# A change to a kernel

A Trainium2 kernel in raw Bass. Each change is traced through the code before it is run; then its result is given, and at the end why.

## The inputs

From the reference program:

~~~python
D_MODEL = 1024
BATCH = 1
SEQ = 256
DEPTH = 2
N_EVEN = (DEPTH + 1) // 2
N_ODD = DEPTH // 2
CHUNK = 64
CONV_K = 4
LN_EPS = 1e-5
NORM_EPS = 1e-6
RET_H = 4
RET_DK = D_MODEL // 8
RET_DV = D_MODEL // 4
ROPE_BASE = 10000.0
ML_H = 4
ML_DK = D_MODEL // 8
ML_DV = D_MODEL // 4
GLA_H = 4
GLA_DK = D_MODEL // 8
GLA_DV = D_MODEL // 4
GLA_RANK = 16
GLA_TAU = 16.0
SSD_HEADDIM = 64
SSD_DINNER = D_MODEL
SSD_H = SSD_DINNER // SSD_HEADDIM
SSD_GROUPS = 4
SSD_HPG = SSD_H // SSD_GROUPS
SSD_N = 128
N_EXPERTS = 16
N_EXPERT_GROUPS = 4
EXPERTS_PER_GROUP = N_EXPERTS // N_EXPERT_GROUPS
TOP_K = 2
GROUP_SCORE_TOPK = 2
D_FF = D_MODEL // 2
DEEPNORM_ALPHA = (2.0 * DEPTH) ** 0.25
DEEPNORM_BETA = (8.0 * DEPTH) ** -0.25
RET_SPLITS = (RET_H * RET_DK, RET_H * RET_DK, RET_H * RET_DV, RET_H * RET_DV)
ML_SPLITS = (ML_H * ML_DK, ML_H * ML_DK, ML_H * ML_DV, ML_H * ML_DV, ML_H, ML_H)
P_AB = sum(RET_SPLITS) + sum(ML_SPLITS)
MIX_AB = RET_H * RET_DV + ML_H * ML_DV
~~~

The reference program's inputs, by name, type and shape:

~~~text
x: float32 [1, 256, 1024]
positions: int32 [1, 256]
w_in_ab: float32 [1, 1024, 6152]
ret_norm_g: float32 [1, 1024]
ml_conv_w: float32 [1, 4, 1024]
ml_conv_b: float32 [1, 1024]
ml_b_i: float32 [1, 4]
ml_b_f: float32 [1, 4]
ml_norm_g: float32 [1, 1024]
w_out_ab: float32 [1, 2048, 1024]
w_in_cd: float32 [1, 1024, 6176]
gla_w_alpha: float32 [1, 16, 512]
gla_b_alpha: float32 [1, 512]
gla_norm_g: float32 [1, 1024]
ssd_conv_w: float32 [1, 4, 2048]
ssd_conv_b: float32 [1, 2048]
ssd_dt_bias: float32 [1, 16]
ssd_a_log: float32 [1, 16]
ssd_d: float32 [1, 16]
ssd_norm_g: float32 [1, 1024]
w_out_cd: float32 [1, 2048, 1024]
w_router: float32 [1024, 16]
b_router: float32 [16]
moe_w_gate: float32 [2, 16, 1024, 512]
moe_w_up: float32 [2, 16, 1024, 512]
moe_w_down: float32 [2, 16, 512, 1024]
ln_mix_g: float32 [2, 1024]
ln_mix_b: float32 [2, 1024]
ln_ffn_g: float32 [2, 1024]
ln_ffn_b: float32 [2, 1024]
~~~

## The kernel

This version passes the check below. Parts that the changes do not touch are left out, as marked.

~~~python
from contextlib import ExitStack
import numpy as np
import concourse.bass as bass
from concourse import mybir
F32 = mybir.dt.float32
I32 = mybir.dt.int32
ALU = mybir.AluOpType
ACT = mybir.ActivationFunctionType
AX = mybir.AxisListType
P = 128
SEQ = 256
TB = SEQ // P
D = 1024
KC = D // P
UNIT = 512
HEADS = 4
DK = 128
DV = 256
FF = 512
# ... lines 20 to 24 left out
GLA_RANK = 16
MIX = 2048
CAUSAL = SEQ + P
# ... lines 28 to 32 left out
GLA_BLOCK = 32
GLA_MID = 15
GLA_CAP = float(np.exp(35.0))
RING = 6
# ... lines 37 to 50 left out
C_ID, C_FREQ, C_CAP = 0, 128, 129
# ... lines 52 to 55 left out
C_ALL = C_RES + P
# ... lines 57 to 65 left out
    half = np.arange(P) % (DK // 2)
# ... lines 67 to 85 left out
MOE_UNITS = 3 * EXPERTS
ROWS_AB = dict(norm=0, conv_w=16, conv_b=48, ln_g=56, ln_b=64, n=72)
ROWS_CD = dict(norm=0, conv_w=16, conv_b=80, b_alpha=96, n=100)
def build(nc, a, out):
    with ExitStack() as ctx:
# ... lines 91 to 95 left out
        bank = [ctx.enter_context(nc.psum_tensor(f"bank{i}", [P, 512], F32)) for i in range(8)]
        ring = sb("ring", [P, RING, KC * UNIT])
        consts = sb("consts", [P, C_ALL])
        h = sb("h", [P, TB, D])
        hT = sb("hT", [P, KC, SEQ])
        feat = sb("feat", [P, 24, SEQ])
        tok = sb("tok", [P, 4, TB, D])
        yT = sb("yT", [P, MIX // P, SEQ])
# ... lines 104 to 106 left out
        cols_cd = sb("cols_cd", [P, ROWS_CD["n"]])
        tail_ab = sb("tail_ab", [P, KC, SLOTS])
        tail_cd = sb("tail_cd", [P, KC, SLOTS])
        w_alpha = sb("w_alpha", [GLA_RANK, HEADS * DK])
# ... lines 111 to 122 left out
        spare = sb("spare", [P, KC * FF // 2])
        ml_den = sb("ml_den", [P, 2, TB])
        prob = spare[:, 0:2 * CAUSAL].rearrange("p (r n) -> p r n", n=CAUSAL)
        gate_row = spare[0:16, 2 * CAUSAL:2 * CAUSAL + 5 * SEQ].rearrange("p (r n) -> p r n", n=SEQ)
# ... lines 127 to 159 left out
        by_chunk = lambda x, n: x.rearrange("p a t -> p (a t)").rearrange("p (k n) -> p k n", n=n)
        token_mix = [by_chunk(yT[:, r:r + 2, :], P) for r in (8, 10, 14, 12)]
# ... lines 162 to 174 stand in the diff
        xg = (feat[:, 0:8, :], hT)
        sil = flat(feat[:, 8:10, :])
        hid = flat(feat[:, 10:12, :])
# ... lines 178 to 202 left out
        ready = [sem(f"bank{i}_ready") for i in range(8)]
        stored = [sem(f"bank{i}_stored") for i in range(8)]
# ... lines 205 to 224 left out
        h_ready = sem("h_ready")
# ... lines 226 to 237 left out
        gate_ok = sem("gate_ok")
# ... lines 239 to 258 left out
        tokens_mixed = sem("tokens_mixed")
# ... lines 260 to 262 left out
        product_done = sem("product_done")
        first_copied = sem("first_copied")
        copied = sem("copied")
        combined = sem("combined")
        activated = sem("activated")
# ... lines 268 to 287 left out
            def claim(self, eng, i, b, k):
                if k:
                    eng.wait_ge(self.stored[b], i * MORE_USES[b] + k)
        uses = [0] * 8
        plan = {}
        fast = {}
        behind = {}
# ... lines 295 to 300 left out
        def fast_job(name):
            plan[name] = {b: uses[b] for b in range(4)}
            fast[name] = len(fast)
            for b in range(4):
                fast_uses[b] = len(fast)
        flip = [0]
        mores = [More(layer) for layer in range(2)]
        def pair_job(name):
            job(name, *((0, 1), (2, 3))[flip[0] % 2])
            flip[0] += 1
# ... lines 311 to 350 left out
        for hd in range(2):
            job(f"s_ret{hd}", 4 + hd % 2)
        job("fix", 5)
        for hd in range(2):
            job(f"y_ret{hd}", 6 + hd % 2)
        for hd in range(2, 4):
            job(f"s_ret{hd}", 4 + hd % 2)
        for hd in range(2, 4):
# ... lines 359 to 361 left out
        for hd in range(2):
            job(f"s_ml{hd}", 4 + hd % 2)
        for hd in range(2):
            job(f"y_ml{hd}", 6 + hd % 2)
        for hd in range(2, 4):
            job(f"s_ml{hd}", 4 + hd % 2)
        for hd in range(2, 4):
# ... lines 369 to 375 left out
        for n in range(2):
            pair_job(f"cd{n}")
        job("cd_sum", 4)
        job("alpha_in", 5)
# ... lines 380 to 403 stand in the diff
            job(f"y_ssd{g}", 6 + g % 2)
# ... lines 405 to 407 left out
        def first_of(name):
            return min(plan[name])
        def wait_ready(eng, name, b):
            eng.wait_ge(ready[b], plan[name][b] + 1)
        def wait_stored(eng, name, b):
            eng.wait_ge(stored[b], plan[name][b] + 1)
        def unit_no(layer, n):
            return layer * (LAYER_UNITS + MOE_UNITS) + n
# ... lines 416 to 418 left out
        def freed(n, half=1):
# ... lines 420 to 467 left out
        second_list = [
# ... lines 469 to 471 left out
            (w_alpha[:, :], a["gla_w_alpha"][0]),
            (ssd_par[:, 0:1], a["ssd_dt_bias"].rearrange("o n -> n o")),
# ... lines 474 to 480 stand in the diff
            return bank[part or (0, 3)[fast[name] % 2]][:, 0:SEQ]
# ... lines 482 to 484 left out
        def place(name, t, c):
# ... lines 486 to 499 stand in the diff
            def load(par, count):
                for dst, src in par:
                    sp.dma_start(dst, src).then_inc(count, 16)
            sp.dma_start(consts[:, 0:C_CAP], a["consts"][:, 0:C_CAP]).then_inc(ident_in, 16)
            for b in range(TB):
                sp.dma_start(h[:, b, :], a["x"][0, b * P:(b + 1) * P, :]).then_inc(x_in[b], 16)
            def stream(n, dst, src):
                if n >= RING:
                    sp.wait_ge(*freed(n - RING))
                half = dst.shape[1] // 2
                sp.dma_start(dst[:, 0:half, :], src[:, 0:half, :]).then_inc(ring_full[n % RING], 16)
# ... lines 511 to 513 left out
            for layer, (units, w_out) in enumerate(((AB_UNITS, "w_out_ab"), (CD_UNITS, "w_out_cd"))):
# ... lines 515 to 534 left out
                def stream_two(n, k, src, half, es=range(2)):
                    rows = slice(half * k // 2, (half + 1) * k // 2)
# ... lines 537 to 553 left out
                def stream_quarters():
                    n = n0 + 6
                    for q in range(4):
# ... lines 557 to 560 left out
                        rows = slice(2 * q, 2 * q + 2)
# ... lines 562 to 564 left out
                def fetch_early(j, half):
                    unit = src_of_early[j]
# ... lines 567 to 628 left out
        def _(pool):
# ... lines 630 to 634 left out
            def mix_weights(name):
                unit, w = fast[name], unit_weights(name)
                pool.wait_ge(weights_mixed, 3 * unit + 1)
                nc.gpsimd.tensor_tensor(w[:, 0:4, SEQ:], w[:, 0:4, SEQ:], w[:, 0:4, 0:SEQ], ALU.subtract) \
                    .then_inc(pool_mixed, 1)
# ... lines 640 to 643 left out
            for n, (g, b, l) in enumerate(lns):
# ... lines 645 to 647 left out
                elif n == 3:
                    wait_ready(pool, f"up1_{EARLY_PAIR // 2}{EARLY_PAIR % 2}", 3)
# ... lines 650 to 665 stand in the diff
            pool.wait_ge(ln_in, 128)
# ... lines 667 to 672 left out
        def _(pe):
# ... lines 674 to 682 stand in the diff
                for t in range(TB):
# ... lines 684 to 702 left out
            def feature_unit(name, n, columns, qs=range(2), lead=None):
# ... lines 704 to 717 left out
            def token_unit(name, n, ts=range(TB), ks=range(KC)):
                unit_in(n)
                w = ring[:, n % RING, :].rearrange("p (k n) -> p k n", k=KC)
                for t in ts:
                    b = list(plan[name])[t]
                    for k in ks:
                        if k == 0:
                            claim(name, b)
                        if t == 0 and k == KC // 2:
                            rest_in(n)
                        last = mm(bank[b][:, :], hT[:, k, t * P:(t + 1) * P], w[:, k, :], k == 0, k == KC - 1)
                        if k == KC - 1:
                            last.then_inc(ready[b], 1)
            def product(name, part, x, y, first):
# ... lines 732 to 745 left out
            def weight_block(n, kh, c):
                return ring[:, n % RING, :].rearrange("p (k n) -> p k n", k=KC)[:, 4 * kh:4 * kh + 4,
                                                                               c * SEQ:(c + 1) * SEQ]
            def first_product(name, n):
                b = (0, 3)[fast[name] % 2]
                if plan[name][b]:
                    pe.wait_ge(stored[b], plan[name][b])
                if fast[name] > 1:
                    pe.wait_ge(copied, 3 * (fast[name] - 1))
                unit_in(n)
                product(name, 0, token_block(0, 0), weight_block(n, 0, 0), True).then_inc(first_done, 1)
            def other_products(name, n, fill=None, gap=None):
                unit, sums = fast[name], mixes(name)
# ... lines 759 to 761 left out
                if unit:
                    pe.wait_ge(combined, 3 * unit - 2)
                product(name, 1, token_block(0, 1), weight_block(n, 1, 0), True).then_inc(product_done, 1)
# ... lines 765 to 786 stand in the diff
            plain = lambda w, k, m: w[:, k, m * P:(m + 1) * P]
            pairs = lambda w, k, m: w[:, k, (m // 2) * SEQ + m % 2:(m // 2 + 1) * SEQ:2]
            def weights_out(layer, u, t, ks=range(4), halves=range(2), done=False):
# ... lines 790 to 1234 left out
            def more_experts(layer, it, i):
                w = mores[layer]
                n0 = unit_no(layer, LAYER_UNITS)
                def weights(pair, j, k):
                    n = n0 + j
                    pe.wait_ge(w.full[n % RING], it * 32 + 16 * (pair + 1))
                    unit = ring[:, n % RING, :].rearrange("p (k n) -> p k n", k=k)
# ... lines 1242 to 1253 left out
                for pair in range(2):
                    rows = lambda k, e: slots_of(xg[0][:, k, :], pair, e)
# ... lines 1256 to 1309 left out
            def turned_half(k):
                if k % 4 == 0:
                    for t in range(TB):
                        wait_stored(pe, f"ffn_turn{t}", list(plan[f"ffn_turn{t}"])[k // 4])
            feature_unit("cd0", unit_no(1, 0), plain, lead=turned_half)
# ... lines 1315 to 1341 stand in the diff
                pe.wait_ge(kscale, hd + 1)
                mm(bank[b][:, P:SEQ], k_far[:, hd % 2, :], dec[:, hd, SEQ:])
                for i in range(SEQ // GLA_BLOCK):
                    j, c = i // 4, i * GLA_BLOCK
                    last = mm(bank[b][:, j * P + c:j * P + c + GLA_BLOCK], k_blocks[:, i, :],
                              feat[:, hd, c:c + GLA_BLOCK])
                last.then_inc(ready[b], 1)
            def y_gla(hd):
# ... lines 1350 to 1377 stand in the diff
            feature_unit("cd8", unit_no(1, 8), plain)
            for u in (6, 7):
                for bb in plan[f"cd{u}"]:
                    wait_stored(pe, f"cd{u}", bb)
# ... lines 1382 to 1389 left out
            def s_ssd(g):
                b = first_of(f"s_ssd{g}")
                claim(f"s_ssd{g}", b)
                if g == 0:
                    for u in (8, 9):
                        for bb in plan[f"cd{u}"]:
                            wait_stored(pe, f"cd{u}", bb)
                score_group(b, feat[:, 16 + g, :], feat[:, 20 + g, :], full).then_inc(ready[b], 1)
            def y_ssd(g):
# ... lines 1399 to 1418 left out
            def sq_ssd(g):
                b = first_of(f"sq_ssd{g}")
                claim(f"sq_ssd{g}", b)
                pe.wait_ge(sq_ready, 2 * g + 2)
# ... lines 1423 to 1438 stand in the diff
            weights_out(1, 1, 0)
            y_ssd(3)
# ... lines 1441 to 1464 left out
        def _(act):
# ... lines 1466 to 1472 left out
            def fn(o, i, f, **kw):
                return nc.scalar.activation(o, i, f, **kw)
# ... lines 1475 to 1481 left out
            def token_unit(name, f, ts=range(TB)):
                i, half = tok_sets[name]
                for t in ts:
                    b = list(plan[name])[t]
                    wait_ready(act, name, b)
                    fn(tok[:, i, t, half * 512:(half + 1) * 512], bank[b][:, :], f).then_inc(stored[b], 1)
            def first_copy(name):
                act.wait_ge(first_done, fast[name] + 1)
                if name == "ab8":
                    act.wait_ge(weights_mixed, 3 * fast["ab7"] + 3)
                fn(place(name, 0, 0), held_part(name, 0), ACT.Copy).then_inc(first_copied, 1)
            def sum_copy(name, *which):
                for i in which:
                    act.wait_ge(product_done, 5 * fast[name] + (2, 3, 4)[i])
                    fn(place(name, *((1, 0), (1, 1), (0, 1))[i]), held_part(name, 0), ACT.Copy).then_inc(copied, 1)
            def activate(name, f):
                i, half = tok_sets[name]
                for t in range(TB):
                    wait_unit(act, name, t)
                    x = tok[:, i, t, half * 512:(half + 1) * 512]
                    fn(x, x, f).then_inc(activated, 1)
# ... lines 1503 to 1522 left out
            def y_turns(layer, cols, parts):
                for n in parts:
                    b = list(plan[f"yturn{layer}_{n}"])[1]
                    wait_ready(act, f"yturn{layer}_{n}", b)
                    for k in range(2):
# ... lines 1528 to 1535 stand in the diff
                       scale=cols[:, w0 + tile0 + m:w0 + tile0 + m + 1],
                       bias=cols[:, b0 + tile0 + m:b0 + tile0 + m + 1]).then_inc(conv_first, 1)
                    act.wait_ge(conv_sum, n_done + m + 1)
                    ins = fn(feat[:, first + m, :], feat[:, first + m, :], ACT.Silu)
                    if m % 2:
                        ins.then_inc(stored[b], 1)
# ... lines 1542 to 1710 left out
            for t in range(TB):
                b = list(plan[f"ffn_turn{t}"])[1]
                wait_ready(act, f"ffn_turn{t}", b)
# ... lines 1714 to 1716 left out
                             scale=cols_ab[:, g:g + 1], bias=cols_ab[:, c:c + 1])
# ... lines 1718 to 1728 stand in the diff
            fn(flat(gtmp), flat(gtmp), ACT.Ln, bias=1.0).then_inc(gate_b, 1)
            def gla_head(hd):
                act.wait_ge(dec_arg, hd + 1)
                fn(dec[:, hd, 0:SEQ], dec[:, hd, 0:SEQ], ACT.Exp, scale=1.0 / GLA_TAU).then_inc(dec_done, 1)
                fn(dec[:, hd, SEQ:], bcum[:, hd, P:], ACT.Exp, scale=1.0 / GLA_TAU,
# ... lines 1734 to 1757 stand in the diff
            conv_unit("cd7", 12, cols_cd, ROWS_CD["conv_w"] + 48, ROWS_CD["conv_b"], 4, 12)
            y_turns(1, cols_cd, (0, 1))
            def ssd_exps(g):
                for r in range(4):
# ... lines 1762 to 1771 stand in the diff
                    fn(yT[:, KC + 2 * g + c, :], feat[:, KC + 2 * g + c, :], ACT.Square).then_inc(sq_ready, 1)
            def norm_rows(g):
# ... lines 1774 to 1780 left out
# ... lines 1781 to 1789 stand in the diff
# ... lines 1790 to 1799 left out
        def _(dve):
# ... lines 1801 to 1848 left out
# ... lines 1849 to 1865 stand in the diff
                    dve.wait_ge(product_done, 5 * unit - 2)
                V.tensor_tensor(sums[1], w[:, 4:8, SEQ:], w[:, 0:4, SEQ:], ALU.subtract).then_inc(weights_mixed, 1)
                dve.wait_ge(weights_mixed, 3 * unit + 1)
                V.tensor_tensor(sums[0], sums[1], w[:, 0:4, 0:SEQ], ALU.add).then_inc(weights_mixed, 1)
            def mix_last(name):
                unit, w, sums = fast[name], unit_weights(name), mixes(name)
                dve.wait_ge(product_done, 5 * unit + 1)
                dve.wait_ge(weights_mixed, 3 * unit + 2)
                V.tensor_tensor(w[:, 4:8, 0:SEQ], w[:, 4:8, 0:SEQ], sums[0], ALU.subtract).then_inc(weights_mixed, 1)
            def blend(name, *which):
                unit = fast[name]
                for i in which:
                    dve.wait_ge(product_done, 5 * unit + (1, 3, 5)[i])
                    if i == 0:
                        dve.wait_ge(first_copied, unit + 1)
                    else:
                        dve.wait_ge(copied, 3 * unit + (2 if i == 1 else 1))
                    o = place(name, *((0, 0), (1, 1), (1, 0))[i])
                    V.tensor_tensor(o, o, held_part(name, 1 if i == 0 else 2), ALU.add).then_inc(combined, 1)
# ... lines 1885 to 1902 left out
            for (dst, n), b in zip(((cols_ab, ROWS_AB["n"]), (cols_cd, ROWS_CD["n"])), plan["params"]):
                wait_ready(dve, "params", b)
# ... lines 1905 to 1914 stand in the diff
            G = gate_row[0:HEADS, :, :]
            link(V.tensor_scalar(G[:, 0, :], bank[b0][0:HEADS, SEQ:512], ml_bias[:, 1:2], None, ALU.add))
            V.tensor_scalar(G[:, 2, :], bank[b0][0:HEADS, 0:SEQ], ml_bias[:, 0:1], None, ALU.add) \
                .then_inc(stored[b0], 1)
# ... lines 1919 to 1934 left out
            b0 = first_of("gate_cols")
# ... lines 1936 to 1983 left out
            def logits_fixed():
                b0 = first_of("fix")
# ... lines 1986 to 2040 left out
            def raw_taps(first, raw0, ms, n_done):
                for i, m in enumerate(ms):
                    dve.wait_ge(conv_first, n_done + i + 1)
                    for back in (1, 2, 3):
                        o = feat[:, first + m, back:SEQ]
                        c = ROWS_AB["conv_w"] + (3 - back) * 8 + raw0 + m
# ... lines 2047 to 2054 stand in the diff
                        o = feat[:, first + m, back:SEQ]
                        c = w0 + (3 - back) * n_tiles + tile0 + m
                        ins = V.scalar_tensor_tensor(
                            out=o, in0=bank[b][:, (m % 2) * SEQ:(m % 2 + 1) * SEQ - back],
                            scalar=cols[:, c:c + 1], in1=o, op0=ALU.mult, op1=ALU.add)
                        link(ins) if back < 3 else ins.then_inc(conv_sum, 1)
# ... lines 2061 to 2333 left out
            def unit_norm(t):
                b = 4 + 2 * t
                V.tensor_scalar(h[:, t, 0:512], bank[b][:, :], mv[:, t, 0:1], rstd[:, t:t + 1],
                                ALU.subtract, ALU.mult).then_inc(stored[b], 1)
# ... lines 2338 to 2343 left out
            unit_norm(1)
# ... lines 2345 to 2350 stand in the diff
                    for b in plan[f"ffn_turn{t}"]:
                        wait_ready(dve, f"ffn_turn{t}", b)
# ... lines 2353 to 2355 left out
                    V.tensor_tensor(h[:, t, :], h[:, t, :], lnp[:, 1, :], ALU.add).then_inc(h_ready, 1)
# ... lines 2357 to 2362 stand in the diff
                                  bank[b][:, :]).then_inc(stored[b], 1)
# ... lines 2364 to 2367 left out
            wait_ready(dve, "alpha_in", 5)
            step(V.tensor_copy(G[:, 0, :], bank[5][0:16, 0:SEQ]))
            V.tensor_scalar(G[:, 4, :], bank[5][0:16, SEQ:], ssd_par[:, 0:1], None, ALU.add).then_inc(stored[5], 1)
# ... lines 2371 to 2376 stand in the diff
            link(V.tensor_scalar(G[:, 1, :], G[:, 2, :], ssd_par[:, 1:2], -1.0, ALU.mult, ALU.mult))
            V.tensor_tensor_scan(G[:, 3, :], ones_row[0:16, :], G[:, 1, :], 0.0, ALU.mult, ALU.add) \
                .then_inc(gate_ok, 1)
            for q, b in enumerate(plan["alpha"]):
                wait_ready(dve, "alpha", b)
                for hd in (2 * q, 2 * q + 1):
                    ins = V.tensor_scalar(bcum[:, hd, :], bank[b][:, (hd % 2) * SEQ:(hd % 2 + 1) * SEQ],
                                          cols_cd[:, ROWS_CD["b_alpha"] + hd:ROWS_CD["b_alpha"] + hd + 1], None,
                                          ALU.add)
# ... lines 2386 to 2396 stand in the diff
            V.tensor_scalar(route[:, 5, :, :], bank[b0][:, 32:64].rearrange("p (t n) -> p t n", t=TB), -1.0,
                            None, ALU.mult).then_inc(stored[b0], 1)
# ... lines 2399 to 2422 left out
            def p_gla(hd):
                b = first_of(f"s_gla{hd}")
                if hd > 1:
                    wait_ready(dve, f"y_gla{hd - 2}", first_of(f"y_gla{hd - 2}"))
                decayed(f"s_gla{hd}", b, hd, QK_SCALE, cmask, 0).then_inc(stored[b], 1)
# ... lines 2428 to 2433 left out
            def y_gla(hd):
                b = first_of(f"y_gla{hd}")
                wait_ready(dve, f"y_gla{hd}", b)
# ... lines 2437 to 2444 stand in the diff
                                                 op0=ALU.mult, op1=ALU.mult)
# ... lines 2446 to 2458 stand in the diff
            y_gla(3)
            taps("cd6", 8, cols_cd, cw, 16, 0, 8)
            taps("cd7", 12, cols_cd, cw, 16, 4, 12)
# ... lines 2462 to 2494 left out
            def ssd_gate(g):
                b = first_of(f"y_ssd{g}")
                wait_ready(dve, f"y_ssd{g}", b)
                for c in range(2):
                    x = feat[:, KC + 2 * g + c, :]
                    ins = V.scalar_tensor_tensor(out=x, in0=x, scalar=ssd_dc[:, 2 * g + c:2 * g + c + 1],
                                                 in1=bank[b][:, c * SEQ:(c + 1) * SEQ], op0=ALU.mult, op1=ALU.add)
# ... lines 2502 to 2509 stand in the diff
            def ssd_norm(g):
                dve.wait_ge(rms_ready, g + 1)
                dve.wait_ge(sq_arg, 2 * g + 2)
                for c in range(2):
                    k = KC + 2 * g + c
                    V.scalar_tensor_tensor(out=yT[:, k, :], in0=feat[:, k, :], scalar=cols_cd[:, k:k + 1],
                                           in1=inv_rms[:, g % 2, :], op0=ALU.mult, op1=ALU.mult).then_inc(y_cols, 1)
# ... lines 2517 to 2526 stand in the diff
            ssd_args(3)
# ... lines 2528 to 2568 left out
~~~

## The check

Each version is built for the chip and then run in the instruction-level simulator with its race detector on. The run must end, and the outputs must be finite and agree with the reference within bounds. A version can fail by a data race, a semaphore race, a deadlock, NaN or inf, wrong values, a read of memory that it has not written, or a refusal by the build. The simulator fills memory that was never written with NaN and refuses most reads of bytes that still belong to an earlier tile.

## Change 1, to the kernel above

~~~diff
--- before.py
+++ after.py
@@ -162,13 +162,14 @@
         weight_mix = [[by_chunk(x[:, 4 * i:4 * i + 4, :], SEQ) for i in range(2)]
                       for x in (rows_of(tok[:, 2, :, :]), feat[:, 0:8, :])]
         conv_raw = rows_of(tok[:, 3, :, :])
+        token_mix = (token_mix, [by_chunk(conv_raw[:, r:r + 2, :], P) for r in (0, 2, 4, 6)])
         dec = yT[:, 0:6, :].rearrange("p a t -> p (a t)").rearrange("p (r n) -> p r n", n=CAUSAL)
         by_head = lambda x: x.rearrange("p a t -> p (a t)").rearrange("p (r n) -> p r n", n=CAUSAL)
-        ssd_dec = (by_head(feat[:, 0:6, :]), tok[:, 1, :, :].rearrange("p a t -> p (a t)")[:, 0:4 * CAUSAL]
+        ssd_dec = (spare[:, 0:4 * CAUSAL].rearrange("p (r n) -> p r n", n=CAUSAL), tok[:, 1, :, :].rearrange("p a t -> p (a t)")[:, 0:4 * CAUSAL]
                    .rearrange("p (r n) -> p r n", n=CAUSAL))
         inv_rms = feat[:, 6:8, :]
         cum_rows = tok[:, 2, :, :].rearrange("p a t -> p (a t)").rearrange("p (r n) -> p r n", n=SEQ)
-        z_rows = tok[:, 3, :, :].rearrange("p a t -> p (a t)").rearrange("p (r n) -> p r n", n=SEQ)
+        z_rows = yT[:, 8:16, :]
         cum_out = nc.dram_tensor("cum_out", (SSD_HEADS, SEQ), F32, kind="Internal").ap()
         mlexp = feat[:, 16:22, :].rearrange("p a t -> p (a t)").rearrange("p (r n) -> p r n", n=CAUSAL)
         flat = lambda x: x.rearrange("p a t -> p (a t)")
@@ -380,24 +381,23 @@
         job("alpha", 6, 7)
         job("dt_cols", 4)
         for n in range(2, 6):
-            pair_job(f"cd{n}")
+            fast_job(f"cd{n}")
         for hd in range(2):
             job(f"s_gla{hd}", 4 + hd % 2)
-        pair_job("cd6")
         for hd in range(2):
             job(f"y_gla{hd}", 6 + hd % 2)
-        pair_job("cd7")
         for hd in range(2, 4):
             job(f"s_gla{hd}", 4 + hd % 2)
-        pair_job("cd8")
         for hd in range(2, 4):
             job(f"y_gla{hd}", 6 + hd % 2)
+        for n in range(6, 10):
+            pair_job(f"cd{n}")
         job("yturn1_0", 4, 5)
         job("yturn1_1", 6, 7)
         for n in range(4):
             job(f"xs_turn{n}", 4 + n)
-        for n in range(9, 12):
-            pair_job(f"cd{n}")
+        for n in range(10, 12):
+            fast_job(f"cd{n}")
         job("mix1", 0, 1, 2, 3)
         for g in range(GROUPS):
             job(f"s_ssd{g}", 4 + g % 2)
@@ -474,7 +474,11 @@
             (ssd_par[:, 1:2], a["ssd_a_log"].rearrange("o n -> n o")),
             (ssd_d[:, :], a["ssd_d"].to_broadcast([P, SSD_HEADS])),
         ]
-        LATE_UNITS = ("ab8", "ab9", "ab10", "ab11")
+        LATE_UNITS = ("ab8", "ab9", "ab10", "ab11", "cd10", "cd11")
+        def unit_of(name):
+            return unit_no(("ab", "cd").index(name[:2]), int(name[2:]))
+        def token_sums(name):
+            return token_mix[name[:2] == "cd"]
         def mixes(name):
             return weight_mix[name in LATE_UNITS]
         def fast_bank(name, part):
@@ -486,14 +490,14 @@
             if name in tok_sets:
                 i, half = tok_sets[name]
                 return tok[:, i, t, half * 512 + c * SEQ:half * 512 + (c + 1) * SEQ]
-            m = {"ab6": 0, "ab7": 4}[name] + 2 * c
-            return conv_raw[:, m:m + 2, t * P:(t + 1) * P]
+            m = {"ab6": 0, "ab7": 4, "cd10": 0, "cd11": 4}[name] + 2 * c
+            return (z_rows if name[:2] == "cd" else conv_raw)[:, m:m + 2, t * P:(t + 1) * P]
         def wait_unit(eng, name, t=None):
             eng.wait_ge(combined, 3 * fast[name] + (1 if t == 0 else 3))
             if t != 1:
                 eng.wait_ge(copied, 3 * fast[name] + 3)
         def unit_weights(name):
-            return ring[:, unit_no(0, int(name[2:])) % RING, :].rearrange("p (k n) -> p k n", k=KC)
+            return ring[:, unit_of(name) % RING, :].rearrange("p (k n) -> p k n", k=KC)
         block = ctx.enter_context(nc.Block())
         @block.sync
         def _(sp):
@@ -650,16 +654,21 @@
                 elif n == 0:
                     pool.wait_ge(y_done, 8)
                 else:
+                    mix_weights("cd2")
                     pool.wait_ge(gate_ok, 2)
                     pool.dma_start(cum_out, gate_row[0:SSD_HEADS, 3, :]).then_inc(cum_stored, 16)
+                    for unit in ("cd3", "cd4", "cd5"):
+                        mix_weights(unit)
                     pool.wait_ge(cum_stored, 16)
-                    pool.wait_ge(h_ready, 2 * TB)
+                    pool.wait_ge(product_done, 5 * fast["cd5"] + 5)
                     for half in range(2):
                         if half:
+                            mix_weights("cd10")
                             pool.wait_ge(cum_used, 1)
                         rows = cum_out[half * KC:(half + 1) * KC, :].rearrange("(o h) t -> o (h t)", o=1)
                         pool.dma_start(cum_rows.rearrange("p r n -> p (r n)"), rows.to_broadcast([P, KC * SEQ])) \
                             .then_inc(cum_in, 16)
+                    mix_weights("cd11")
                     pool.wait_ge(cum_used, 2)
                 pool.dma_start(lnp[:, 0, :], a[g][l:l + 1, :].to_broadcast([P, D])).then_inc(ln_in, 16)
                 pool.dma_start(lnp[:, 1, :], a[b][l:l + 1, :].to_broadcast([P, D])).then_inc(ln_in, 16)
@@ -674,9 +683,11 @@
             def claim(name, b):
                 if plan[name][b]:
                     pe.wait_ge(stored[b], plan[name][b])
-                if behind[name, b]:
-                    pe.wait_ge(combined, 3 * behind[name, b])
-                    pe.wait_ge(copied, 3 * behind[name, b])
+                units = behind[name, b]
+                if units and b in (1, 2):
+                    pe.wait_ge(combined, 3 * units - (2 if b == 1 else 0))
+                elif units:
+                    pe.wait_ge(copied, 3 * (units if (units - 1) % 2 == (b == 3) else units - 1))
             def mm(o, l, r, start=True, stop=True):
                 return nc.tensor.matmul(o, l, r, start=start, stop=stop)
             def turn_h(tag):
@@ -765,22 +776,22 @@
                 if fill:
                     fill()
                 pe.wait_ge(weights_mixed, 3 * unit + 2)
-                pe.wait_ge(tokens_mixed, 3)
+                pe.wait_ge(tokens_mixed, 4 * (name[:2] == "cd") + 3)
                 pe.wait_ge(first_copied, unit + 1)
-                product(name, 0, token_mix[1], sums[0], False).then_inc(product_done, 1)
+                product(name, 0, token_sums(name)[1], sums[0], False).then_inc(product_done, 1)
                 if plan[name][2]:
                     pe.wait_ge(stored[2], plan[name][2])
                 if unit:
                     pe.wait_ge(combined, 3 * unit)
-                product(name, 2, token_mix[2], sums[1], True)
+                product(name, 2, token_sums(name)[2], sums[1], True)
                 pe.wait_ge(copied, 3 * unit + 1)
                 pe.wait_ge(pool_mixed, 1 * (unit + 1))
-                product(name, 0, token_mix[0], weight_block(n, 0, 1), False).then_inc(product_done, 1)
+                product(name, 0, token_sums(name)[0], weight_block(n, 0, 1), False).then_inc(product_done, 1)
                 if gap:
                     gap()
                 pe.wait_ge(copied, 3 * unit + 2)
-                pe.wait_ge(tokens_mixed, 4)
-                product(name, 0, token_mix[3], weight_block(n, 1, 1), False).then_inc(product_done, 1)
+                pe.wait_ge(tokens_mixed, 4 * (name[:2] == "cd") + 4)
+                product(name, 0, token_sums(name)[3], weight_block(n, 1, 1), False).then_inc(product_done, 1)
                 pe.wait_ge(weights_mixed, 3 * unit + 3)
                 pe.wait_ge(combined, 3 * unit + 2)
                 product(name, 2, token_block(1, 1), weight_block(n, 1, 0), False).then_inc(product_done, 1)
@@ -1315,27 +1326,28 @@
             feature_unit("cd1", unit_no(1, 1), plain)
             pe.wait_ge(par_second, 16 * len(second_list))
             column_groups("cd_sum", tail_cd)
-            token_unit("cd2", unit_no(1, 2), (0,), range(0, 2))
+            first_product("cd2", unit_no(1, 2))
             fold_groups("alpha_in", "cd_sum", GLA_RANK)
-            token_unit("cd2", unit_no(1, 2), (0,), range(2, 4))
-            wait_stored(pe, "alpha_in", 5)
-            for q, b in enumerate(plan["alpha"]):
-                claim("alpha", b)
-                for hd in (2 * q, 2 * q + 1):
-                    last = mm(bank[b][:, (hd % 2) * SEQ:(hd % 2 + 1) * SEQ], w_alpha[:, hd * DK:(hd + 1) * DK],
-                              gate_row[0:16, 0, :])
-                last.then_inc(ready[b], 1)
-            token_unit("cd2", unit_no(1, 2), (0,), range(4, KC))
-            b0 = first_of("dt_cols")
-            claim("dt_cols", b0)
-            pe.wait_ge(gate_ok, 2)
-            for q, row in enumerate((2, 3)):
-                for t in range(TB):
-                    last = nc.tensor.transpose(bank[b0][:, (q * TB + t) * 16:(q * TB + t + 1) * 16],
-                                               gate_row[0:16, row, t * P:(t + 1) * P],
-                                               consts[0:16, C_ID:C_ID + 16])
-            last.then_inc(ready[b0], 1)
-            token_unit("cd2", unit_no(1, 2), (1,))
+            def alphas():
+                wait_stored(pe, "alpha_in", 5)
+                for q, b in enumerate(plan["alpha"]):
+                    claim("alpha", b)
+                    for hd in (2 * q, 2 * q + 1):
+                        last = mm(bank[b][:, (hd % 2) * SEQ:(hd % 2 + 1) * SEQ], w_alpha[:, hd * DK:(hd + 1) * DK],
+                                  gate_row[0:16, 0, :])
+                    last.then_inc(ready[b], 1)
+            def step_turns():
+                first_product("cd3", unit_no(1, 3))
+                b0 = first_of("dt_cols")
+                claim("dt_cols", b0)
+                pe.wait_ge(gate_ok, 2)
+                for q, row in enumerate((2, 3)):
+                    for t in range(TB):
+                        last = nc.tensor.transpose(bank[b0][:, (q * TB + t) * 16:(q * TB + t + 1) * 16],
+                                                   gate_row[0:16, row, t * P:(t + 1) * P],
+                                                   consts[0:16, C_ID:C_ID + 16])
+                last.then_inc(ready[b0], 1)
+            other_products("cd2", unit_no(1, 2), alphas, step_turns)
             def s_gla(hd):
                 b = first_of(f"s_gla{hd}")
                 claim(f"s_gla{hd}", b)
@@ -1350,28 +1362,24 @@
                 b = first_of(f"y_gla{hd}")
                 claim(f"y_gla{hd}", b)
                 wait_stored(pe, f"s_gla{hd}", first_of(f"s_gla{hd}"))
-                if hd == 0:
-                    for u in (2, 3):
-                        for bb in plan[f"cd{u}"]:
-                            wait_stored(pe, f"cd{u}", bb)
+                if hd % 2 == 0:
+                    wait_unit(pe, ("cd2", "cd3")[hd // 2])
                 values("", b, 0, lambda j: tok[:, 0, j, hd * DV:(hd + 1) * DV],
                        slots=prob[:, hd % 2, :]).then_inc(ready[b], 1)
-            token_unit("cd3", unit_no(1, 3), (0,))
-            s_gla(0)
-            token_unit("cd3", unit_no(1, 3), (1,))
-            s_gla(1)
-            y_gla(0)
-            token_unit("cd4", unit_no(1, 4), (0,))
-            y_gla(1)
-            token_unit("cd4", unit_no(1, 4), (1,))
-            s_gla(2)
-            token_unit("cd5", unit_no(1, 5), (0,))
+            def second_gla_unit():
+                first_product("cd4", unit_no(1, 4))
+                s_gla(0)
+            def third_gla_unit():
+                first_product("cd5", unit_no(1, 5))
+                s_gla(1)
+            other_products("cd3", unit_no(1, 3), None, second_gla_unit)
+            other_products("cd4", unit_no(1, 4), lambda: y_gla(0), third_gla_unit)
+            other_products("cd5", unit_no(1, 5), lambda: y_gla(1), lambda: s_gla(2))
+            feature_unit("cd6", unit_no(1, 6), plain, (0,))
+            s_gla(3)
             y_gla(2)
-            token_unit("cd5", unit_no(1, 5), (1,), range(KC // 2))
-            s_gla(3)
-            token_unit("cd5", unit_no(1, 5), (1,), range(KC // 2, KC))
+            feature_unit("cd6", unit_no(1, 6), plain, (1,))
             y_gla(3)
-            feature_unit("cd6", unit_no(1, 6), plain)
             feature_unit("cd7", unit_no(1, 7), plain)
             y_turn(1, 0)
             y_turn(1, 1)
@@ -1423,16 +1431,17 @@
                 for c in range(2):
                     last = mm(bank[b][:, 0:SEQ], all_ones, yT[:, KC + 2 * g + c, :], c == 0, c == 1)
                 last.then_inc(ready[b], 1)
-            feature_unit("cd10", unit_no(1, 10), plain, (0,))
-            s_ssd(0)
-            s_ssd(1)
-            feature_unit("cd10", unit_no(1, 10), plain, (1,))
-            y_ssd(0)
-            feature_unit("cd11", unit_no(1, 11), plain, (0,))
-            y_ssd(1)
-            s_ssd(2)
-            s_ssd(3)
-            feature_unit("cd11", unit_no(1, 11), plain, (1,))
+            first_product("cd10", unit_no(1, 10))
+            def first_ssd_scores():
+                first_product("cd11", unit_no(1, 11))
+                s_ssd(0)
+                s_ssd(1)
+            def last_ssd_scores():
+                y_ssd(1)
+                s_ssd(2)
+                s_ssd(3)
+            other_products("cd10", unit_no(1, 10), None, first_ssd_scores)
+            other_products("cd11", unit_no(1, 11), lambda: y_ssd(0), last_ssd_scores)
             turned(1, (0, 1))
             weights_out(1, 0, 0)
             y_ssd(2)
@@ -1528,8 +1537,8 @@
                         c = 4 * n + 2 + k
                         ins = fn(yT[:, c, :], bank[b][:, k * SEQ:(k + 1) * SEQ], ACT.Copy, scale=cols[:, c:c + 1])
                         step(ins) if k == 0 else ins.then_inc(stored[b], 1)
-            def conv_unit(name, first, cols, w0, b0, tile0, n_done):
-                for m in range(4):
+            def conv_unit(name, first, cols, w0, b0, tile0, n_done, ms=range(4)):
+                for m in ms:
                     b = list(plan[name])[m // 2]
                     wait_ready(act, name, b)
                     fn(feat[:, first + m, :], bank[b][:, (m % 2) * SEQ:(m % 2 + 1) * SEQ], ACT.Identity,
@@ -1718,11 +1727,13 @@
                 ins.then_inc(stored[b], 1)
             act.wait_ge(par_second, 16 * len(second_list))
             groups_out("cd_sum")
+            first_copy("cd2")
             act.wait_ge(gate_a, 3)
             step(fn(gate_row[0:16, 2, :], gate_row[0:16, 1, :], ACT.Exp, scale=-1.0))
             settle()
             step(fn(gate_row[0:16, 2, :], gate_row[0:16, 2, :], ACT.Ln, bias=1.0))
             fn(ssd_par[:, 1:2], ssd_par[:, 1:2], ACT.Exp).then_inc(gate_b, 1)
+            sum_copy("cd2", 0)
             act.wait_ge(gate_a, 4)
             step(fn(flat(gtmp), flat(gtmp), ACT.Exp, scale=-1.0))
             settle()
@@ -1734,24 +1745,44 @@
                    bias=edge[:, 1, hd:hd + 1]).then_inc(kexp, 1)
                 fn(k_far[:, hd % 2, :], bcum[:, hd, 0:P], ACT.Exp, scale=-1.0 / GLA_TAU,
                    bias=edge[:, 0, hd:hd + 1]).then_inc(kexp, 1)
-                if hd:
+            def gla_blocks(hd, half):
+                if hd and half == 0:
                     wait_ready(act, f"s_gla{hd - 1}", first_of(f"s_gla{hd - 1}"))
-                for i in range(SEQ // GLA_BLOCK):
+                for i in range(4 * half, 4 * half + 4):
                     s, k = i // 4 * P, 8 * hd + i
                     fn(k_blocks[:, i, :], bcum[:, hd, s:s + P], ACT.Exp, scale=-1.0 / GLA_TAU,
                        bias=gate_col[:, 0, :, :].rearrange("p a b -> p (a b)")[:, k:k + 1]).then_inc(kexp, 1)
+            sum_copy("cd2", 1)
+            first_copy("cd3")
             act.wait_ge(gate_a, 5)
             gla_head(0)
-            token_unit("cd2", ACT.Copy)
-            token_unit("cd3", ACT.Copy, (0,))
+            sum_copy("cd2", 2)
+            gla_blocks(0, 0)
+            sum_copy("cd3", 0)
+            gla_blocks(0, 1)
+            sum_copy("cd3", 1)
+            first_copy("cd4")
+            sum_copy("cd3", 2)
             gla_head(1)
-            token_unit("cd3", ACT.Copy, (1,))
+            gla_blocks(1, 0)
+            sum_copy("cd4", 0)
+            gla_blocks(1, 1)
+            sum_copy("cd4", 1)
+            first_copy("cd5")
+            sum_copy("cd4", 2)
             gla_head(2)
-            token_unit("cd4", ACT.Silu)
+            gla_blocks(2, 0)
+            sum_copy("cd5", 0)
+            gla_blocks(2, 1)
+            sum_copy("cd5", 1)
+            activate("cd4", ACT.Silu)
+            sum_copy("cd5", 2)
             root(1, mv[:, :, 1])
             root(1, mv[:, :, 1])
             gla_head(3)
-            token_unit("cd5", ACT.Silu)
+            gla_blocks(3, 0)
+            gla_blocks(3, 1)
+            activate("cd5", ACT.Silu)
             root(1, mv[:, :, 1])
             root(1, mv[:, :, 1])
             conv_unit("cd6", 8, cols_cd, ROWS_CD["conv_w"] + 48, ROWS_CD["conv_b"], 0, 8)
@@ -1762,10 +1793,11 @@
                     act.wait_ge(dec_arg, HEADS + 4 * g + r + 1)
                     fn(ssd_dec[g % 2][:, r, :], ssd_dec[g % 2][:, r, :], ACT.Exp).then_inc(dec_done, 1)
             def z_unit(name, first):
-                for q, b in enumerate(plan[name]):
-                    wait_ready(act, name, b)
-                    fn(z_rows[:, first + 2 * q:first + 2 * q + 2, :].rearrange("p r n -> p (r n)"), bank[b][:, :],
-                       ACT.Silu).then_inc(stored[b], 1)
+                for c in (1, 0):
+                    act.wait_ge(combined, 3 * fast[name] + (2 if c else 3))
+                    act.wait_ge(copied, 3 * fast[name] + 3)
+                    rows = flat(z_rows[:, first + 2 * c:first + 2 * c + 2, :])
+                    fn(rows, rows, ACT.Silu).then_inc(activated, 1)
             def squares(g):
                 for c in range(2):
                     act.wait_ge(sq_arg, 2 * g + c + 1)
@@ -1781,9 +1813,18 @@
                 fn(inv_rms[:, g % 2, :], inv_rms[:, g % 2, :], ACT.Exp, scale=-0.5).then_inc(rms_ready, 1)
             ssd_exps(0)
             conv_unit("cd8", 16, cols_cd, ROWS_CD["conv_w"] + 48, ROWS_CD["conv_b"], 8, 16)
-            conv_unit("cd9", 20, cols_cd, ROWS_CD["conv_w"] + 48, ROWS_CD["conv_b"], 12, 20)
+            conv_unit("cd9", 20, cols_cd, ROWS_CD["conv_w"] + 48, ROWS_CD["conv_b"], 12, 20, (0, 1))
+            first_copy("cd10")
+            conv_unit("cd9", 20, cols_cd, ROWS_CD["conv_w"] + 48, ROWS_CD["conv_b"], 12, 20, (2,))
+            sum_copy("cd10", 0)
+            conv_unit("cd9", 20, cols_cd, ROWS_CD["conv_w"] + 48, ROWS_CD["conv_b"], 12, 20, (3,))
+            sum_copy("cd10", 1)
+            first_copy("cd11")
+            sum_copy("cd10", 2)
             ssd_exps(1)
+            sum_copy("cd11", 0, 1)
             z_unit("cd10", 0)
+            sum_copy("cd11", 2)
             z_unit("cd11", 4)
             squares(0)
             squares(1)
@@ -1849,17 +1890,18 @@
             dve.wait_ge(trig_done, 2)
             step(V.tensor_scalar(trig[:, 1, 0:SEQ], trig[:, 0, SEQ:512], -1.0, None, ALU.mult))
             link(V.tensor_copy(trig[:, 1, SEQ:512], trig[:, 0, 0:SEQ]))
-            def mix_tokens(*which):
+            def mix_tokens(layer, *which):
+                before, token_sum = 4 * layer, token_mix[layer]
                 half = lambda t, kh: hT[:, 4 * kh:4 * kh + 4, t * P:(t + 1) * P]
-                terms = ((half(1, 0), half(1, 1), ALU.add, 0), (token_mix[0], half(0, 0), ALU.subtract, 1),
-                         (half(0, 0), half(1, 0), ALU.subtract, 0), (half(0, 1), token_mix[1], ALU.subtract, 3))
+                terms = ((half(1, 0), half(1, 1), ALU.add, 0), (token_sum[0], half(0, 0), ALU.subtract, 1),
+                         (half(0, 0), half(1, 0), ALU.subtract, 0), (half(0, 1), token_sum[1], ALU.subtract, 3))
                 for i in which:
                     x, y, op, done = terms[i]
-                    dve.wait_ge(tokens_mixed, done) if done else None
-                    V.tensor_tensor(token_mix[i], x, y, op).then_inc(tokens_mixed, 1)
+                    dve.wait_ge(tokens_mixed, before + done) if done else None
+                    V.tensor_tensor(token_sum[i], x, y, op).then_inc(tokens_mixed, 1)
             def mix_weights(name):
                 unit, w, sums = fast[name], unit_weights(name), mixes(name)
-                n = unit_no(0, int(name[2:]))
+                n = unit_of(name)
                 dve.wait_ge(ring_full[n % RING], landed(n))
                 dve.wait_ge(ring_rest[n % RING], landed(n))
                 if unit:
@@ -1905,10 +1947,10 @@
                 V.tensor_copy(dst[:, :], bank[b][:, 0:n]).then_inc(stored[b], 1)
             for n in range(2):
                 wait_stored(dve, f"x_turn{n}", list(plan[f"x_turn{n}"])[1])
-            mix_tokens(0, 2)
+            mix_tokens(0, 0, 2)
             rotate("ab1", 4, lambda: mix_weights("ab2"))
             dve.wait_ge(rot_ready, 4)
-            mix_tokens(1, 3)
+            mix_tokens(0, 1, 3)
             dve.wait_ge(par_late, 16 * (len(par_list) - PAR_FIRST))
             b0 = first_of("gates")
             wait_ready(dve, "gates", b0)
@@ -2047,8 +2089,8 @@
                         ins = V.scalar_tensor_tensor(out=o, in0=conv_raw[:, raw0 + m, 0:SEQ - back],
                                                      scalar=cols_ab[:, c:c + 1], in1=o, op0=ALU.mult, op1=ALU.add)
                         link(ins) if back < 3 else ins.then_inc(conv_sum, 1)
-            def taps(name, first, cols, w0, n_tiles, tile0, n_done):
-                for m in range(4):
+            def taps(name, first, cols, w0, n_tiles, tile0, n_done, ms=range(4)):
+                for m in ms:
                     b = list(plan[name])[m // 2]
                     dve.wait_ge(conv_first, n_done + m + 1)
                     for back in (1, 2, 3):
@@ -2345,6 +2387,10 @@
             hidden(0)
             hidden(1)
             scaled_router(1)
+            for t in range(TB):
+                for b in plan[f"ffn_turn{t}"]:
+                    wait_stored(dve, f"ffn_turn{t}", b)
+            mix_tokens(1, 0, 2, 1, 3)
             def gained():
                 dve.wait_ge(ln_in, 64)
                 for t in range(TB):
@@ -2357,6 +2403,8 @@
             for u, first in ((0, 0), (1, 4)):
                 if u:
                     gained()
+                    dve.wait_ge(h_ready, 2 * TB)
+                    mix_weights("cd2")
                 for q, b in enumerate(plan[f"cd{u}"]):
                     wait_ready(dve, f"cd{u}", b)
                     V.tensor_copy(feat[:, first + 2 * q:first + 2 * q + 2, :].rearrange("p k t -> p (k t)"),
@@ -2371,6 +2419,7 @@
             wait_stored(dve, "alpha_in", 5)
             V.scalar_tensor_tensor(out=G[:, 1, :], in0=G[:, 4, :], scalar=-1.0, in1=G[:, 4, :], op0=ALU.mult,
                                    op1=ALU.max).then_inc(gate_a, 1)
+            blend("cd2", 0)
             dve.wait_ge(gate_b, 2)
             link(V.scalar_tensor_tensor(out=G[:, 2, :], in0=G[:, 4, :], scalar=0.0, in1=G[:, 2, :],
                                         op0=ALU.max, op1=ALU.add))
@@ -2386,11 +2435,14 @@
                     ins.then_inc(stored[b], 1) if hd % 2 else step(ins)
                 wait_stored(dve, "alpha", b)
             V.scalar_tensor_tensor(out=gtmp, in0=bcum, scalar=-1.0, in1=bcum, op0=ALU.mult, op1=ALU.max).then_inc(gate_a, 1)
+            mix_last("cd2")
             dve.wait_ge(gate_b, 3)
             link(V.scalar_tensor_tensor(out=gtmp, in0=bcum, scalar=0.0, in1=gtmp, op0=ALU.min, op1=ALU.subtract))
             link(V.memset(dec[:, 0, 0:SEQ], 1.0))
             for hd in range(HEADS):
                 link(V.tensor_tensor_scan(bcum[:, hd, :], dec[:, 0, 0:SEQ], gtmp[:, hd, :], 0.0, ALU.mult, ALU.add))
+            blend("cd2", 1)
+            mix_weights("cd3")
             b0 = first_of("dt_cols")
             wait_ready(dve, "dt_cols", b0)
             link(V.tensor_copy(gate_col[:, 1, :, :], bank[b0][:, 0:32].rearrange("p (t n) -> p t n", t=TB)))
@@ -2437,8 +2489,7 @@
                 square_mean(lambda t: bank[b][:, t * DV:(t + 1) * DV])
                 wait_root()
                 cols = slice(hd * DV, (hd + 1) * DV)
-                for bb in plan["cd4" if hd < 2 else "cd5"]:
-                    wait_stored(dve, "cd4" if hd < 2 else "cd5", bb)
+                dve.wait_ge(activated, (5 if hd < 2 else 6) * TB)
                 for t in range(TB):
                     ins = V.scalar_tensor_tensor(out=tok[:, 1, t, cols], in0=bank[b][:, t * DV:(t + 1) * DV],
                                                  scalar=rstd[:, t:t + 1], in1=tok[:, 1, t, cols],
@@ -2446,13 +2497,28 @@
                     ins.then_inc(stored[b], 1) if t else step(ins)
             cw = ROWS_CD["conv_w"]
             gla_head(0)
+            blend("cd2", 2)
+            blend("cd3", 0)
+            mix_last("cd3")
+            blend("cd3", 1)
+            mix_weights("cd4")
             p_gla(0)
             gla_head(1)
+            blend("cd3", 2)
+            blend("cd4", 0)
+            mix_last("cd4")
+            blend("cd4", 1)
+            mix_weights("cd5")
             p_gla(1)
+            blend("cd4", 2)
             gla_head(2)
+            blend("cd5", 0)
+            mix_last("cd5")
+            blend("cd5", 1)
             y_gla(0)
+            p_gla(2)
             y_gla(1)
-            p_gla(2)
+            blend("cd5", 2)
             gla_head(3)
             p_gla(3)
             y_gla(2)
@@ -2502,8 +2568,7 @@
                     step(ins) if c == 0 else ins.then_inc(stored[b], 1)
                 wait_stored(dve, f"y_ssd{g}", b)
                 settle()
-                bz = list(plan[f"cd{10 + g // 2}"])[g % 2]
-                wait_stored(dve, f"cd{10 + g // 2}", bz)
+                dve.wait_ge(activated, 6 * TB + 2 * (g // 2) + 2 - g % 2)
                 for c in range(2):
                     x = feat[:, KC + 2 * g + c, :]
                     V.tensor_tensor(x, x, z_rows[:, 2 * g + c, :], ALU.mult).then_inc(sq_arg, 1)
@@ -2517,10 +2582,21 @@
             ssd_args(0)
             taps("cd8", 16, cols_cd, cw, 16, 8, 16)
             xs_by_dt()
+            mix_weights("cd10")
             ssd_args(1)
-            taps("cd9", 20, cols_cd, cw, 16, 12, 20)
+            taps("cd9", 20, cols_cd, cw, 16, 12, 20, (0, 1, 2))
+            blend("cd10", 0)
+            taps("cd9", 20, cols_cd, cw, 16, 12, 20, (3,))
+            mix_last("cd10")
+            blend("cd10", 1)
+            mix_weights("cd11")
             ssd_probs(0)
+            blend("cd10", 2)
             ssd_probs(1)
+            blend("cd11", 0)
+            mix_last("cd11")
+            blend("cd11", 1)
+            blend("cd11", 2)
             ssd_gate(0)
             ssd_args(2)
             ssd_gate(1)
~~~

### Trace

1. Hunks in order.
 - Views: `token_mix` becomes a pair (yT rows for layer 0, `conv_raw` = tok[:,3] for layer 1). `ssd_dec[0]` moves from feat[0:6] to `spare[:, 0:4 * CAUSAL]`. `z_rows` moves from tok[:,3] to yT[8:16].
 - Jobs: cd2..cd5 and cd10, cd11 become `fast_job` on banks 0-3; cd6..cd9 stay pair jobs, in new places.
 - Helpers: `unit_of`, `token_sums`, `LATE_UNITS`, `place`.
 - Pool: `mix_weights` for six units; the h_ready wait is replaced by product_done.
 - PE: `claim` waits are split per bank; layer 1 is reordered around `first_product` and `other_products`.
 - ACT: copies, `gla_blocks`, `z_unit`, cd9 split.
 - DVE: `mix_tokens(1, ...)`, blends, activated waits.

2. Spare. The size is KC*FF//2 = 2048 words. `prob` is 0:768. `gate_row` begins at 768, so row 3 is 1536:1792. `ssd_dec[0]` is 0:1536, covering prob and gate rows 0, 1, 2. Could it destroy row 3 while Pool stores `gate_row[0:SSD_HEADS, 3, :]`? Row 3 starts exactly where ssd_dec ends. Rows 0 and 2 are read by alpha and dt_cols, whose results DVE consumes long before `ssd_args(0)`. `prob` is last read by PE y_gla(3), and DVE waits for that bank before ssd_args. Closed for printed users. Any prefetch into spare lies in the left-out sync lines.

3. feat[0:8] becomes `mixes("cd10")`. Its q rows were last read by s_gla(3), its k rows by DVE's own gla_head(3) before that; `p_gla(3)` precedes on DVE. `inv_rms` = feat[6:8] is written after squares(0), which needs sq_arg from ssd_gate(0), issued after `blend("cd11", 2)`, which waits for all five cd11 products. The order holds.

4. z_rows against squares. `squares` writes yT[KC+2g+c], now the same bytes as z_rows[2g+c]. Does it overwrite an unread gate? It waits `sq_arg >= 2g+c+1`, and that increment is on the multiply that reads this row. yturn1 writes stop at yT row 4*1+2+1 = 7. Closed.

5. Counts in `z_unit`. The order is c=1 then c=0. Copies go to (t,c) = (0,0), (1,0), (1,1), (0,1); blends go to (0,0), (1,1), (1,0). For c=1, combined +2 and copied +3 cover (1,1) and (0,1). For c=0, +3 is right. Gates wait `6 * TB + 2 * (g // 2) + 2 - g % 2`: 14, 13, 16, 15; rows for g=0 are c=0, the second increment. cd4 and cd5 wait 10 and 12, which needs 8 layer 0 increments; the formula is consistent across all six users.

6. `claim`. With `units` = number of fast jobs, bank 1 is drained by blend 0 of the last unit: 3*units-2. Bank 2 needs 3*units. Banks 0 and 3 alternate. Taking fast["cd2"] = 10 (ab2..ab11), cd6 has units = 14: bank 3 belongs to cd5 (13) and needs copied 42; bank 0 belongs to cd4 and needs 39. The expression `(units - 1) % 2 == (b == 3)` gives exactly these. Bank reuse is ordered.

7. Tokens. `mix_tokens(1, 0, 2, 1, 3)` waits 4+1 and 4+3; increments reach 5, 6, 7, 8. PE waits 7 before sums 1, 2 and 0, and 8 before sum 3. hT is complete because DVE waits stored for each ffn_turn bank. tok[:,3] stays free of z_rows now, so the sums survive to cd11.

8. Deadlock walk, cd2 (u=10). PE: first product, alpha_in, product 1 (51), alphas, product 2 (52), product 3 (53), gap with cd3's first product and dt_cols, then 54 and 55. ACT: first_copy, gates, sum_copy 0 at 52, Ln, sum_copy 1 at 53, first_copy cd3. DVE: blend 0 at 51, gates, alpha evacuation, mix_last, blend 1 at 53, mix cd3. Pool's cd2 mix needs only weights_mixed 31. Every wait points to an earlier item.

9. cd3 with gla_head(0). DVE may wait in gla_head(0) for all kexp of head 0. ACT puts `sum_copy("cd3", 0)` between the halves; it needs product_done 57. Does 57 need blend cd2 2, which DVE issues after gla_head? Product 2 of cd3 only needs weights, tokens and first_copied; the combined 33 wait comes after its increment. So the second half runs and DVE gets to `blend("cd2", 2)`. The same shape serves cd4 (62) with head 1 and y_gla(0), where wait_unit cd2 is already met.

10. cd5: DVE runs y_gla(0), needing a root from ACT. ACT first does activate cd4 (combined 39, issued before) and sum_copy cd5 2 at 69, which needs PE's s_gla(2); its kscale 3 came from gla_head(2) before. Then cd6 half, s_gla(3), y_gla(2), y_gla(3) meet p_gla(3) and two roots. No cycle.

11. cd10/cd11. ACT: cd9 tiles 0 and 1, first_copy cd10, tile 2, sum_copy cd10 0, tile 3. Product 1 needs bank 1. If cd9 sits on banks (2,3), bank 2 is stored at tile 1 and bank 3 at tile 3 before cd11's first product. On (0,1) instead, bank 1 would wait for tile 3, which stands behind product 72: a hang. The parity depends on pair jobs left out between; cd9 has cd1's pair. The printed lines do not settle it, though the split is shaped for (2,3).

12. Pool in that phase: mix cd10 before cum_used 1, and DVE mixes cd10 before ssd_args(1). Mix cd11 follows the second broadcast and DVE mixes cd11 before ssd_args(2). Neither blocks. cum_rows shares tok[:,2] with the cd2..cd5 sums; `product_done` 70 is the last cd5 product, after every mix. The lnp overwrite keeps h_ready through DVE's wait before `mix_weights("cd2")`.

13. Legality. New Pool operands are SBUF ring views; the Trainium skill's PSUM page bars GpSimd from PSUM, and none is used. The blends take one PSUM input each, within that page's limit of one PSUM tensor input for a VectorE instruction.

14. Weighing. Printed counts, banks and aliases all agree. Remaining risk sits in unprinted lines: slot freeing, spare prefetch, product orientation for cd10 and cd11, and cd9's pair. The riskiest new access is squares over z_rows in yT[8:16], closed by `act.wait_ge(sq_arg, 2 * g + c + 1)`. The forecast is a pass.

Verdict before the run: it passes the check (chance of passing: 66 in 100).

### Result

The version passed the check. It also gave the right result on a Trainium2 chip.

## Why change 1 passed

A near version failed with a data race:

~~~text
RaceCondition: Single-core race (core 0)
READ(hT) without proper synchronization with prior op WRITE(hT) which is DVE instruction #422, but this READ is only synchronized with DVE instructions through #417.
Prior Instruction I-6897 : DVE TensorScalarPtr wait:S[bank2_ready]>=21 out=[dt.float32@hT_set+128:[[2048, 128], [1, 128]]] in=[dt.float32@bank2_set:[[512, 128], [1, 128]], dt.float32@cols_ab_set+56:[[72, 128], [1, 1]], dt.float32@cols_ab_set+64:[[72, 128], [1, 1]]] op0=AluOpType.mult reverse0=False op1=AluOpType.add reverse1=False apply_transpose=False is_tensor_scalar_addr=False is_scalar_tensor_tensor=False is_tensor_tensor_scan=False negate_second_output=False 
[cut]
~~~

From that version to this one:

~~~diff
--- before.py
+++ after.py
@@ -1796,4 +1796,5 @@
                 for c in (1, 0):
                     act.wait_ge(combined, 3 * fast[name] + (2 if c else 3))
+                    act.wait_ge(copied, 3 * fast[name] + 3)
                     rows = flat(z_rows[:, first + 2 * c:first + 2 * c + 2, :])
                     fn(rows, rows, ACT.Silu).then_inc(activated, 1)
@@ -2388,5 +2389,6 @@
             scaled_router(1)
             for t in range(TB):
-                wait_stored(dve, f"ffn_turn{t}", list(plan[f"ffn_turn{t}"])[1])
+                for b in plan[f"ffn_turn{t}"]:
+                    wait_stored(dve, f"ffn_turn{t}", b)
             mix_tokens(1, 0, 2, 1, 3)
             def gained():
@@ -2402,4 +2404,5 @@
                 if u:
                     gained()
+                    dve.wait_ge(h_ready, 2 * TB)
                     mix_weights("cd2")
                 for q, b in enumerate(plan[f"cd{u}"]):
~~~

It holds most narrowly where layer 1 starts reading `hT` for the new token sums. The `ffn_turn` results reach `hT` by two engines: ACT takes `list(plan[f"ffn_turn{t}"])[1]`, and DVE likely evacuates the other bank. The new `mix_tokens(1, 0, 2, 1, 3)` then reads `hT` on DVE.

This version waits first, for each t, with `for b in plan[f"ffn_turn{t}"]:` and `wait_stored(dve, f"ffn_turn{t}", b)`, so both halves are covered. The near version waited only for `list(plan[f"ffn_turn{t}"])[1]`, ACT's bank.

Its message fits. The prior write is DVE instruction #422, a TensorScalarPtr waiting on bank2_ready, reading bank2 and `cols_ab` and writing `hT` at +128, the second token block. The READ was synchronized with DVE only through #417. The reader is cut from the message; likely it is a DVE `mix_tokens` add or subtract.

The deciding rule comes from the Trainium skill's VectorE page: the DRAIN after an instruction does not make a same-engine read-after-write safe, and a semaphore is one remedy. If the cut reader is on DVE, the message shows that the checker enforces it. Whether the near version gives wrong sums on a chip was not run.

The trace in hindsight. Step 7 decided it: "DVE waits stored for each ffn_turn bank" is exactly the wait that the near version lacked, though the step does not say that DVE must wait on its own writes.

Step 11 is false in "pair jobs left out between": from cd1 to cd9 every `pair_job` is printed; the unprinted ones stand before cd0. Its hang on banks (0, 1) was left open, and the pass rules it out. The steps' other recounted values hold, among them copied 42 and 39 in step 6 and activated 14, 13, 16, 15 in step 5.

Step 6 assumed `fast["cd2"]` = 10, and steps 2 and 11 rested on left-out lines. Step 14 ranked the squares over `z_rows` as riskiest, not the `hT` read.

To carry over. When a new VectorE instruction reads a buffer that VectorE and another engine each fill in part, check for a semaphore wait on VectorE's own writes as well as on the other engine's.
